# A change to a kernel

A Trainium2 kernel in raw Bass. Each change is traced through the code before it is run; then its result is given, and at the end why.

## The inputs

From the reference program:

~~~python
D_MODEL = 1024
BATCH = 1
SEQ = 512
DEPTH = 2
D_CONV = D_MODEL
CONV_WIDTH = 3
RET_HEADS = 4
RET_QK_DIM = 128
RET_V_DIM = 256
RET_QK = RET_HEADS * RET_QK_DIM
RET_V = RET_HEADS * RET_V_DIM
CHUNK = 128
ROPE_BASE = 10000.0
D_FF = 4 * D_MODEL
EPS = 1e-6
MAX_START = 1024
IN_SIZES = (D_CONV, D_CONV, D_CONV, RET_QK, RET_QK, RET_V, RET_V, D_MODEL, D_MODEL)
D_IN = 3 * D_CONV + 2 * RET_QK + 2 * RET_V + 2 * D_MODEL
DEPTH_2 = 1
GRID_W = 64
CTX_LEN = 256
N_MIXERS = 2
N_MOD = 6
NORM_EPS = 1e-6
NA_HEADS = 16
NA_HEAD_DIM = D_MODEL // NA_HEADS
NA_WIN_H = 8
NA_WIN_W = 16
HY_FILTER_WIDTH = 64
HY_EMB_DIM = 33
HY_BANDS = (HY_EMB_DIM - 1) // 2
HY_SHORT_WIDTH = 3
HY_DECAY_TARGET = 1e-2
HY_SHORT_DECAY_PCT = 0.3
HY_LONG_DECAY_PCT = 1.5
D_FF_2 = 2816
FFN_CONV_WIDTH = 3
_drawn_inputs = setup_inputs
def setup_inputs(seed=0):
    out = dict(first_inputs(seed))
    for name, value in second_inputs(seed + 1).items():
        if name != "x":
            out[name + "_2"] = value
    return out
def setup_inputs(seed=0):
    import zlib
    import numpy as np
    out = dict(_drawn_inputs(seed))
    spreads = {}
    factors = {'ret_norm': 6.576,
     'norm_final': 2.727,
     'l0_norm1_2': 7.842,
     'l0_na_q_gain_2': 8.0,
     'l0_na_k_gain_2': 8.0,
     'l0_na_rpb_2': 8.0,
     'l0_ffn_conv_b_2': 31.567,
     'l0_norm2_2': 8.0}
    for name, (base, spread) in spreads.items():
        noise = np.random.default_rng([zlib.crc32(name.encode()), seed]).standard_normal(out[name].shape)
        drawn = base * np.exp(spread * noise) if base else spread * noise
        out[name] = __import__('jax').numpy.asarray(drawn.astype(out[name].dtype))
    for name, factor in factors.items():
        out[name] = (out[name] * factor).astype(out[name].dtype)
    return out
~~~

## The kernel

This version passes the check below. Parts that the changes do not touch are left out, as marked.

~~~python
from contextlib import ExitStack
import numpy as np
import concourse.bass as bass
from concourse import mybir
F32 = mybir.dt.float32
F32R = mybir.dt.float32r
I32 = mybir.dt.int32
ACT = mybir.ActivationFunctionType
ALU = mybir.AluOpType
AX_X = mybir.AxisListType.X
P = 128
D = 1024
DT = D // P
S = 512
DEPTH = 2
EPS = 1e-6
RING = 4
BLK = DT * P
RH, RQK, RV = 4, 128, 256
# ... lines 20 to 22 left out
FF_GROUPS = FF // D
V_WIDE = 512
V_TILES = D // V_WIDE
QK_JOBS = 2 * RH
V_JOBS = RH * RV // P
G_JOBS = RH * RV // P
PAIR_JOBS = 2 * DT
CONV_JOBS = 3 * DT
O_JOBS = DT
JOB_V = 0
JOB_QK = JOB_V + V_JOBS
JOB_G = JOB_QK + QK_JOBS
JOB_RET = JOB_G + G_JOBS
JOB_CONV = JOB_RET + PAIR_JOBS
JOB_MIX = JOB_CONV + CONV_JOBS
JOB_O = JOB_MIX + PAIR_JOBS
JOB_FF = JOB_O + O_JOBS
FF_GROUP_JOBS = 2 * DT
LAYER_JOBS = JOB_FF + FF_GROUPS * FF_GROUP_JOBS
# ... lines 42 to 44 left out
TILE_OG = TILE_QK + QK_JOBS
# ... lines 46 to 53 left out
EV_MIX = EV_CONV + DT
EV_FF = EV_MIX + DT
EV_LAYER = EV_FF + FF_GROUPS * DT
# ... lines 57 to 65 left out
GRID_W, GRID_H = 64, S // 64
NH, HD = 16, 64
WIN = 16
CT = CTX // P
TILES = NH // 2
# ... lines 71 to 79 left out
HEAD_KEYS = S + CTX
# ... lines 81 to 95 left out
ATT_JOB = DEPTH * LAYER_JOBS
ATT_ROUND = ATT_JOB // RING
ATT_JOBS = 3 * TILES
WO_JOB = ATT_JOB + ATT_JOBS
WO_ROUND = WO_JOB // RING
WO_AHEAD = 4
FF2_ROUND = WO_ROUND + DT // RING
ATT_TILE = DEPTH * LAYER_TILES
ATT_EV = DEPTH * EV_LAYER
SH1, SC1, G1, SH2, SC2, G2 = range(6)
PAR_NORM1 = 0
PAR_NORM2 = PAR_NORM1 + DT
# ... lines 108 to 114 left out
PAR_KG = PAR_QG + 1
# ... lines 116 to 129 left out
def build(nc, x, ctx_in, weights, mod_weights, params, positions, decay, key_mask, rpb, block_ones, ident, out):
    ROUNDS = weights.shape[0] // RING
# ... lines 132 to 134 left out
    with ctx:
        sem = lambda name: ctx.enter_context(nc.semaphore(name))
        KB = 1024
# ... lines 138 to 148 left out
        w_raw = at("w_raw", 144 * KB, [RING, BLK])
        w_hi = at("w_hi", 160 * KB, [RING, BLK], F32R)
        w_lo = at("w_lo", 176 * KB, [RING, BLK], F32R)
# ... lines 152 to 207 left out
        w_hi_ready = sem("w_hi_ready")
        w_lo_ready = sem("w_lo_ready")
# ... lines 210 to 213 left out
        ss_ready = sem("ss_ready")
# ... lines 215 to 283 left out
        def job_of(T, kind):
            return ATT_JOB + 3 * T + ("k", "q", "v").index(kind)
# ... lines 286 to 292 left out
        def _(sp):
# ... lines 294 to 296 left out
            for q in range(RING):
                sp.dma_start(w_raw[:, q, :], weights[q]).then_inc(w_loaded[q], 16)
            def load_rounds(first, last):
                with sp.Fori(first, last) as i:
                    for q in range(RING):
                        sp.wait_ge(w_lo_ready, i * RING + (q - RING + 1))
                        sp.dma_start(w_raw[:, q, :], weights[i * RING + q]).then_inc(w_loaded[q], 16)
            load_rounds(1, ATT_ROUND)
            sp.wait_ge(jobs_done, ATT_JOB - FF_GROUP_JOBS + RING)
            sp.dma_start(ctx_sb[:, :, :], ctx_in).then_inc(ctx_loaded, 16)
            def load(n):
                sp.wait_ge(w_lo_ready, n - RING + 1)
                sp.dma_start(w_raw[:, n % RING, :], weights[n]).then_inc(w_loaded[n % RING], 16)
            def load_reach(head):
                if head + 2 < NH:
                    sp.wait_ge(bias_ready, head + 1)
                    sp.dma_start(toeplitz[:, head % 2, :], rpb[head + 2]).then_inc(toep_loaded[head % 2], 16)
            for n in range(ATT_JOB, ATT_JOB + 2 * RING - 1):
                load(n)
            for T in range(TILES):
                n = ATT_JOB + 3 * T + 2 * RING - 1
                load(n)
                load_reach(2 * T)
                load(n + 1)
                load_reach(2 * T + 1)
                load(n + 2)
            load(WO_JOB + 2 * RING - 1)
            load_rounds(WO_ROUND + 2, ROUNDS)
            for m in range(DT):
                sp.wait_ge(bank_free, ROUNDS * RING - DT + RING + m + 1)
                sp.dma_start(out[:, m, :], X[:, m, :]).then_inc(out_stored, 16)
# ... lines 328 to 342 stand in the diff
                pool.wait_ge(toep_loaded[head % 2], (head // 2 + 1) * 16)
                if head >= BIAS_SLOTS:
                    T, a = divmod(head - BIAS_SLOTS, 2)
                    pool.wait_ge(min_ready, 2 * STEPS * T + 2 * (STEPS - 1) + a + 1)
                for kind in range(3):
                    n = REAL_KEYS[kind]
                    o = (head % BIAS_SLOTS) * BIAS_LEN + kind * KEYS + REAL[kind].start
                    t = TOEPLITZ_OFF[kind]
                    last = nc.gpsimd.tensor_tensor(
# ... lines 352 to 369 stand in the diff
                for a, (l, r) in enumerate(((0, 0), (0, 1), (1, 0))):
                    mm = nc.tensor.matmul(dst, w[l], xs[r], start=start and a == 0, stop=stop and a == 2)
                return mm
            def job(n, q, hi, lo, tiles, kt=DT):
                pe.wait_ge(w_lo_ready, n + 1)
                pe.wait_ge(bank_free, n + 1)
                for k in range(kt):
                    if tiles is not None:
                        pe.wait_ge(tiles_ready, tiles + (k + 1))
                    mm = product(ps[:, q, :], (w_hi[:, q, k * P:(k + 1) * P], w_lo[:, q, k * P:(k + 1) * P]),
                                 (hi[:, k, :], lo[:, k, :]), k == 0, k == kt - 1)
                mm.then_inc(jobs_done, 1)
            def jobs(n0, count, hi, lo, tiles, kt=DT, before=None):
                with pe.Fori(0, count // RING) as i:
                    for q in range(RING):
                        if before is not None and q == 0:
                            pe.wait_ge(*before)
                        job(n0 + i * RING + q, q, hi, lo, tiles, kt)
            def norm_sum(v):
                pe.wait_ge(ss_ready, v + 1)
                nc.tensor.matmul(ps[:, NORM_BANK, :], ones[:, :], E[:, SUMSQ, :], start=True,
                                 stop=True).then_inc(ms_ready, 1)
            def value_jobs(n0, tiles):
                pe.wait_ge(bank_free, n0 + RING)
                for i in range(V_JOBS // RING):
                    for q in range(RING):
                        pe.wait_ge(w_lo_ready, n0 + i * RING + (q + 1))
                        for kk in range(V_TILES):
                            k = q * V_TILES + kk
                            pe.wait_ge(tiles_ready, tiles + (k + 1))
                            for t in range(TOK):
                                mm = product(ps[:, i * TOK + t, :],
                                             (H_hi[:, k, t * P:(t + 1) * P], H_lo[:, k, t * P:(t + 1) * P]),
                                             [w[:, q, kk * V_WIDE:(kk + 1) * V_WIDE] for w in (w_hi, w_lo)],
# ... lines 404 to 445 left out
            for L in range(DEPTH):
                n = L * LAYER_JOBS
                tiles = L * LAYER_TILES
                norm_sum(2 * L)
                value_jobs(n + JOB_V, tiles + TILE_H)
                jobs(n + JOB_QK, QK_JOBS, H_hi, H_lo, tiles + TILE_H)
                attention(L)
                jobs(n + JOB_G, G_JOBS, H_hi, H_lo, tiles + TILE_H, before=(dev_ready, L * RH + RH))
                with pe.Fori(0, PAIR_JOBS // RING) as i:
                    for q in range(RING):
                        if q % 2 == 0:
                            job(n + JOB_RET + i * RING + q, q, H_hi, H_lo, tiles + TILE_H)
                        else:
                            job(n + JOB_RET + i * RING + q, q, C_hi, C_lo, tiles + TILE_OG)
                jobs(n + JOB_CONV, CONV_JOBS, H_hi, H_lo, tiles + TILE_H)
                with pe.Fori(0, PAIR_JOBS // RING) as i:
                    for q in range(RING):
                        if q % 2 == 0:
                            job(n + JOB_MIX + i * RING + q, q, H_hi, H_lo, tiles + TILE_H)
                        else:
                            job(n + JOB_MIX + i * RING + q, q, B_hi, B_lo, tiles + TILE_BZ)
                jobs(n + JOB_O, O_JOBS, A_hi, A_lo, tiles + TILE_MIX)
                norm_sum(2 * L + 1)
                with pe.Fori(0, FF_GROUPS // 2) as g2:
                    for half, (hi, lo) in enumerate(((A_hi, A_lo), (C_hi, C_lo))):
                        g = g2 * 2 + half
                        ng = n + JOB_FF + g2 * (2 * FF_GROUP_JOBS) + half * FF_GROUP_JOBS
                        jobs(ng, DT, H_hi, H_lo, tiles + TILE_H2)
                        jobs(ng + DT, DT, hi, lo, tiles + TILE_FF + g2 * (2 * DT) + half * DT)
# ... lines 475 to 488 left out
            def weight_tiles(n, k):
                q = n % RING
                return w_hi[:, q, k * P:(k + 1) * P], w_lo[:, q, k * P:(k + 1) * P]
            def dense(T, kind, first, last):
                n = job_of(T, kind)
                if first == 0:
                    pe.wait_ge(w_lo_ready, n + 1)
# ... lines 496 to 501 left out
                for k in range(first, last):
# ... lines 503 to 506 left out
                if last == DT:
                    mm.then_inc(jobs_done, 1)
            def dense_ctx(T, kind):
                n = job_of(T, kind)
                pe.wait_ge(w_lo_ready, n + 1)
# ... lines 512 to 548 left out
            def scores(g):
# ... lines 550 to 556 left out
                first = (T % 2) * HEAD_KEYS + KEY0[i]
                for a, (l, r) in enumerate(((0, 0), (0, 1), (1, 0))):
                    for head in range(2):
                        rows = slice(HD * head, HD * head + HD)
                        mm = nc.tensor.matmul(
                            ps[:, SCORE_BANKS[head], :], (q_hi, q_lo)[l][rows, T % 2, i * P:(i + 1) * P],
                            (k_hi, k_lo)[r][rows, first:first + 2 * step].rearrange("p (a n) -> p a n", n=step)[:, :, 0:KEYS],
# ... lines 564 to 592 left out
            def output(m, first, last):
                if first == 0:
                    pe.wait_ge(w_lo_ready, WO_JOB + m + 1)
                    if m == 0:
                        pe.wait_ge(sq_ready["q"], TILES)
                    else:
                        pe.wait_ge(vt_ready, 2 * TILES)
                    if m == 3:
                        pe.wait_ge(v_ready, 2 * TILES)
                for k in range(first, last):
                    pe.wait_ge(o_split, k + 1)
                    mm = product(ps[:, m, :], weight_tiles(WO_JOB + m, k), (A_hi[:, k, :], A_lo[:, k, :]),
                                 k == 0, k == DT - 1)
                if last == DT:
# ... lines 607 to 626 left out
            for t in range(TILES):
                T, after = t + 1, t + 2
                for p in range(STEPS):
                    g = STEPS * t + p
                    turn(g, 0)
                    if T < TILES:
# ... lines 633 to 636 left out
                    if after < TILES:
# ... lines 638 to 641 left out
                    if t == TILES - 2 and p == 2:
                        output(0, 0, 2)
                    if t == TILES - 2 and p == 3:
                        output(0, 5, 6)
                        output(1, 0, 1)
                    if t == TILES - 1 and p == 0:
                        output(1, 4, 6)
                    if t == TILES - 1 and p == 1:
                        output(2, 3, 5)
                    if t == TILES - 1 and p >= 2:
                        output(3, 2 * p - 2, 2 * p)
                    turn(g, 1)
                    if g + 1 < TILES * STEPS:
# ... lines 655 to 657 left out
                    if T < TILES:
# ... lines 659 to 667 left out
                    if after < TILES:
# ... lines 669 to 679 left out
                    if t == TILES - 2 and p == 2:
                        output(0, 2, 5)
                        turn_values(T, 1)
                    if t == TILES - 2 and p == 3:
                        output(1, 1, 4)
                    if t == TILES - 1 and p == 0:
                        output(2, 0, 3)
                    if t == TILES - 1 and p == 1:
# ... lines 688 to 693 left out
            jobs(WO_JOB + WO_AHEAD, DT - WO_AHEAD, A_hi, A_lo, None)
            norm_sum(2 * DEPTH + 2)
            n, tile = FF2_ROUND * RING, ATT_TILE + 2 * DT
            for g, kt in enumerate(FF2_GROUPS):
                hi, lo = ((A_hi, A_lo), (B_hi, B_lo))[g % 2]
                jobs(n, 2 * kt, H_hi, H_lo, ATT_TILE + DT)
                jobs(n + 2 * kt, DT, hi, lo, tile, kt)
                n += 2 * kt + DT
                tile += kt
        @block.scalar
        def _(act):
            act.dma_start(par[:, :], params).then_inc(par_loaded, 16)
            act.dma_start(z_pos[:, :], positions).then_inc(par_loaded, 16)
            def ahead(r, q):
                s = (q + RING - 1) % RING
                m = r if q == 0 else r + 1
                if isinstance(m, int) and m >= ROUNDS:
# ... lines 711 to 713 left out
                nc.scalar.activation(w_hi[:, s, :], w_raw[:, s, :], ACT.Copy).then_inc(w_hi_ready, 1)
            def ahead_at(n):
                ahead(n // RING if n % RING == RING - 1 else n // RING - 1, (n + 1) % RING)
            def phase(r0, rounds, epilogue=None, per_body=1):
                with act.Fori(0, rounds // per_body) as i:
# ... lines 719 to 735 left out
            def first_high(q):
                act.wait_ge(w_loaded[q], 16)
                nc.scalar.activation(w_hi[:, q, :], w_raw[:, q, :], ACT.Copy).then_inc(w_hi_ready, 1)
# ... lines 739 to 757 left out
            for L in range(DEPTH):
                r = L * (LAYER_JOBS // RING)
                high_parts(2 * L)
                phase(r + JOB_V // RING, 1)
# ... lines 762 to 765 left out
                phase(r + JOB_V // RING + 1, (V_JOBS + QK_JOBS) // RING - 1)
# ... lines 767 to 775 left out
                phase(r + JOB_G // RING, G_JOBS // RING,
                      lambda r, i, s: evacuate(r, s, ACT.Sigmoid, Bf[:, s, :]))
                phase(r + JOB_RET // RING, PAIR_JOBS // RING, gates(Bf))
# ... lines 779 to 781 left out
                phase(r + JOB_CONV // RING, CONV_JOBS // RING, conv_in, per_body=3)
                phase(r + JOB_MIX // RING, PAIR_JOBS // RING, gates(Cf))
                phase(r + JOB_O // RING, O_JOBS // RING)
                root(2 * L + 1)
                high_parts(2 * L + 1)
                with act.Fori(0, FF_GROUPS) as g:
                    rg = r + JOB_FF // RING + g * (FF_GROUP_JOBS // RING)
                    act.wait_ge(mod_used, L * FF_GROUPS + g + 1)
                    act.dma_start(mod_w[:, :, :], mod_weights[L * FF_GROUPS + g]).then_inc(mod_loaded, 16)
                    phase(rg, DT // RING, lambda r, i, s: evacuate(r, s, ACT.Relu, E[:, s, :]))
                    phase(rg + DT // RING, DT // RING)
# ... lines 793 to 795 left out
            act.wait_ge(jobs_done, ATT_JOB + RING)
# ... lines 797 to 815 left out
            def projected(T, kind):
                if kind == "kc":
                    return ps[:, CTX_BANK, 0:CTX], k_lo_f[:, (T % 2) * HEAD_KEYS + S:(T % 2 + 1) * HEAD_KEYS]
                if kind == "k":
                    return ps[:, job_of(T, kind) % 2, :], k_lo_f[:, (T % 2) * HEAD_KEYS:(T % 2) * HEAD_KEYS + S]
                return ps[:, job_of(T, kind) % 2, :], q_lo_f[:, T % 2, :]
            def squares(T, kind):
# ... lines 823 to 825 left out
                else:
                    act.wait_ge(jobs_done, job_of(T, kind) + RING + 1)
# ... lines 828 to 852 left out
            ahead_at(ATT_JOB + 3)
# ... lines 854 to 860 left out
            ahead_at(ATT_JOB + 4)
            ahead_at(ATT_JOB + 5)
# ... lines 863 to 870 left out
            for t in range(TILES):
                T, after = t + 1, t + 2
                for p in range(STEPS):
                    g = STEPS * t + p
                    copy_turned(g, 0)
                    if p == 3 and after < TILES:
# ... lines 877 to 879 left out
                    if p == 1 and T < TILES:
                        if t == 0:
                            act.wait_ge(ctx_mm, 2)
                        ahead_at(job_of(after, "k"))
                    if g + 1 < TILES * STEPS:
                        for head in range(2):
                            exponential(g + 1, head)
                        if p == 0 and T < TILES:
# ... lines 888 to 890 left out
                    if p == 0 and T < TILES:
                        head_roots(T, "q")
                    if p == 3 and after < TILES:
                        head_roots(after, "kc")
                        head_roots(after, "k")
                    if T < TILES and p == 1:
                        ahead_at(job_of(after, "k") + 1)
                    if T < TILES and p == 2:
                        ahead_at(job_of(after, "k") + 2)
                    if t == TILES - 2 and p == 3:
                        ahead_at(WO_JOB + 3)
            for n in range(WO_JOB + RING, WO_JOB + DT + RING - 1):
# ... lines 903 to 905 left out
            r, m0 = FF2_ROUND, 0
            for g, kt in enumerate(FF2_GROUPS):
                def gate(r, i, s):
# ... lines 909 to 913 left out
                    m = i * 2 + (m0 + t)
# ... lines 915 to 917 left out
                phase(r, 2 * kt // RING, gate)
                if g < len(FF2_GROUPS) - 1:
                    phase(r + 2 * kt // RING, DT // RING)
                else:
                    for k in range(DT):
                        ahead(ROUNDS - DT // RING + k // RING, k % RING)
                r += (2 * kt + DT) // RING
                m0 += kt
        @block.vector
        def _(dve):
            fence = dve.drain
            V = nc.vector
            def split(whole, hi, lo, ready=tiles_ready):
                fence()
# ... lines 932 to 937 stand in the diff
                dve.wait_ge(jobs_done, r * RING + (q + 1 + RING))
            def sum_squares(m, first):
                fence()
                V.tensor_tensor(E[:, 0, :], X[:, m, :], X[:, m, :], ALU.mult)
                fence()
# ... lines 943 to 956 stand in the diff
                scaled(0)
# ... lines 958 to 964 stand in the diff
                add = V.tensor_tensor(X[:, m, :], X[:, m, :], ps[:, q, :], ALU.add)
                add.then_inc(bank_free, 1)
                if squares:
                    return sum_squares(m, first)
            V.memset(ones[:, :], 1.0)
            V.memset(eps[:, :], EPS)
            def add_square(m):
                fence()
                if m == 0:
                    return V.tensor_copy(E[:, SUMSQ, :], Hf[:, 0, :])
                return V.tensor_tensor(E[:, SUMSQ, :], E[:, SUMSQ, :], Hf[:, m, :], ALU.add)
            def rope_angles():
                dve.wait_ge(par_loaded, 32)
                V.tensor_copy(Cf[:, 0, :], z_pos[:, :])
# ... lines 979 to 995 left out
                                           op0=ALU.mult, op1=ALU.add)
                    fence()
                    if which == 0:
                        V.tensor_scalar(Cf[:, 2, :], Cf[:, 2, :], HALF_PI, None, ALU.add)
                        fence()
                    V.tensor_scalar(Cf[:, 4 + which, :], Cf[:, 2, :], PI_LOW, -PI_LOW, ALU.min, ALU.max)
                fence()
                V.tensor_scalar(Cf[P // 2:P, 5, :], Cf[P // 2:P, 5, :], -1.0, None, ALU.mult).then_inc(angles_ready, 1)
            pair_sum = lambda dst, a, b: V.tensor_tensor(Hf[:, dst:dst + 2, :], Hf[:, a:a + 2, :], Hf[:, b:b + 2, :], ALU.add)
            dve.wait_ge(x_squared, 2)
            pair_sum(0, 0, 2)
            dve.wait_ge(x_squared, X_PARTS)
            pair_sum(4, 4, 6)
            fence()
# ... lines 1010 to 1025 stand in the diff
                        fence()
                        V.tensor_scalar(small[:, 2:4], small[:, 0:2], -1.0 / RV, None, ALU.mult)
                        fence()
                        for h in range(2):
                            last = V.tensor_scalar(Cf[:, 0, h * RV:(h + 1) * RV], bank[:, h, :],
                                                   small[:, 2 + h:3 + h], None, ALU.add)
                        if i == 0:
# ... lines 1033 to 1042 stand in the diff
                        V.tensor_tensor(Cf[:, 0, :], ps[:, q, :], rope[:, 0, :], ALU.mult)
                        V.tensor_tensor(Cf[half:P, 1, :], ps[0:half, q, :], rope[0:half, 1, :], ALU.mult)
                        V.tensor_tensor(Cf[0:half, 1, :], ps[half:P, q, :], rope[half:P, 1, :],
                                        ALU.mult).then_inc(bank_free, 1)
                        fence()
# ... lines 1048 to 1053 stand in the diff
                    dve.wait_ge(sc_ready, L * (RH * TOK) + (u + 1))
                    if u >= 3:
                        dve.wait_ge(pv_done, L * (RH * TOK) + (u - 2))
                    V.tensor_tensor(st_tmp[:, u % 2, 0:n], ps[:, RET_BANKS[u % 3], 0:n], decay_sb[:, h, 0:n], ALU.mult)
                    split(st_tmp[:, u % 2, 0:n], ST[:, u % 3, 0, 0:n], ST[:, u % 3, 1, 0:n], st_ready)
                for i in range(G_JOBS // RING):
                    for q in range(RING):
                        m = i * RING + q
                        if m % 2 == 0:
                            dve.wait_ge(dev_ready, L * RH + (m // 2 + 1))
                            V.reciprocal(Af[:, m // 2, :], Af[:, m // 2, :])
                        fence()
                        dve.wait_ge(ev_ready, L * EV_LAYER + (EV_G + m + 1))
                        V.tensor_tensor(Bf[:, 4, :], Bf[:, q, :], ps[:, q, :], ALU.mult).then_inc(bank_free, 1)
                        V.scalar_tensor_tensor(out=Bf[:, 5, :], in0=Clf[:, m, :], scalar=column(PAR_RET + m, L),
                                               in1=Af[:, m // 2, :], op0=ALU.mult, op1=ALU.mult)
# ... lines 1070 to 1081 stand in the diff
                        s = 3 * t
                        rs = lambda s: r + JOB_CONV // RING + i * 3 + s // RING
                        m = i * RING + t
                        dve.wait_ge(ev_ready, L * EV_LAYER + i * RING + (EV_CONV + t + 1))
                        job_done(rs(s + 1), (s + 1) % RING)
                        V.tensor_tensor(z[:, t % 2, 2:S + 2], Cf[:, s % RING, :], ps[:, (s + 1) % RING, :],
                                        ALU.mult).then_inc(bank_free, 2)
                        fence()
                        V.tensor_scalar(Cf[:, 4, :], z[:, t % 2, 2:S + 2], column(PAR_CONV + 2 * DT, L, m), None, ALU.mult)
                        fence()
                        V.scalar_tensor_tensor(out=Cf[:, 5, :], in0=z[:, t % 2, 1:S + 1],
                                               scalar=column(PAR_CONV + DT, L, m), in1=Cf[:, 4, :],
                                               op0=ALU.mult, op1=ALU.add)
                        fence()
                        V.scalar_tensor_tensor(out=Cf[:, 4, :], in0=z[:, t % 2, 0:S],
# ... lines 1097 to 1106 stand in the diff
                        dve.wait_ge(ev_ready, L * EV_LAYER + i * 2 + (EV_MIX + q // 2 + 1))
                        job_done(r + JOB_MIX // RING + i, q + 1)
                        V.tensor_tensor(Cf[:, 4, :], Cf[:, q, :], ps[:, q + 1, :], ALU.mult).then_inc(bank_free, 2)
# ... lines 1110 to 1127 stand in the diff
                    for who, tiles, acc in ((1, MOD_CTX, ctx_acc[:, :, :]), (0, MOD_GROUP, mod_w[:, :, 0:P])):
                        if k == 0:
                            step = V.tensor_scalar(acc, mod_w[:, 0:tiles, 0:P], cond[:, 0, who:who + 1], None, ALU.mult)
                            fence()
                        else:
                            step = V.scalar_tensor_tensor(out=acc, in0=mod_w[:, 0:tiles, k * P:(k + 1) * P],
# ... lines 1134 to 1155 stand in the diff
                                par[:, bass.ds(lanes + PAR_BMOD, 2 * MOD_LAYER)], ALU.add)
                lanes = L * (2 * DT)
                V.tensor_tensor(mod_ctx[:, bass.ds(lanes, 2 * DT)], ps[:, MOD_BANK, 2 * MOD_LAYER:2 * MOD_LAYER + 2 * DT],
                                par[:, bass.ds(lanes + PAR_BCTX, 2 * DT)], ALU.add)
            def by_column(ap):
                return ap.rearrange("p (r c) -> p c r", c=GRID_W)
            def in_columns(ap):
                return ap.rearrange("p (c r) -> p c r", r=GRID_H)
            for a, (which, who, gain) in enumerate(((SC1, 0, PAR_N1), (SC1, 1, PAR_N1), (SC2, 0, PAR_N2))):
                fence()
                tiles = MOD_CTX if which < 2 else MOD_REST
                V.scalar_tensor_tensor(out=gains[:, a * DT:(a + 1) * DT].rearrange("p (g s) -> p g s", s=tiles),
                                       in0=all_of(which, who), scalar=1.0,
                                       in1=par[:, gain:gain + DT].rearrange("p (g s) -> p g s", s=tiles),
                                       op0=ALU.add, op1=ALU.mult)
# ... lines 1171 to 1174 left out
            for m in range(DT + 1):
# ... lines 1176 to 1179 left out
                if m:
                    dve.wait_ge(xn_squared, m)
                    last = add_square(m - 1)
            last.then_inc(ss_ready, 1)
            dve.wait_ge(ctx_squared, 1)
            V.tensor_reduce(ctx_sum[:, :], ctx_sq[:, :, :].rearrange("p k t -> p t k"), AX_X,
                            ALU.add).then_inc(ctx_ss_ready, 1)
            def adaptive(v, gain0, shift, columns_order):
                dve.wait_ge(rt_ready, v + 1)
                V.reciprocal(E[:, ROOT, :], E[:, ROOT, :])
                fence()
                def scaled(m):
                    src, rstd, dst = X[:, m, :], E[:, ROOT, :], Hlf[:, m, :]
                    if columns_order:
# ... lines 1194 to 1200 stand in the diff
                                           op1=ALU.subtract).then_inc(tiles_ready, 1)
                scaled(0)
# ... lines 1203 to 1209 stand in the diff
            fence()
            for m in range(DT + 1):
                if m < DT:
                    V.scalar_tensor_tensor(out=HC_lo_f[:, m, :], in0=ctx_sb[:, m, :],
                                           scalar=gains[:, DT + m:DT + m + 1], in1=ctx_root[:, :],
                                           op0=ALU.mult, op1=ALU.mult).then_inc(hc_scaled, 1)
                if m:
                    dve.wait_ge(hc_high, m)
                    V.scalar_tensor_tensor(out=HC_lo[:, m - 1, :], in0=HC_lo_f[:, m - 1, :],
                                           scalar=vector(SH1, m - 1, 1), in1=HC_hi[:, m - 1, :].bitcast(F32),
                                           op0=ALU.add, op1=ALU.subtract).then_inc(hc_ready, 1)
            V.memset(bias[:, BIAS_SLOTS * BIAS_LEN:], 0.0)
            for slot in range(BIAS_SLOTS):
                V.memset(bias[:, slot * BIAS_LEN + REAL[0].stop:slot * BIAS_LEN + KEYS], MASKED)
# ... lines 1224 to 1226 left out
            def item_parts(T, kind):
                if kind == "q":
                    return [x[:, T % 2, :] for x in (q_lo_f, q_hi, q_lo)]
                first = (T % 2) * HEAD_KEYS + (S if kind == "kc" else 0)
                return [x[:, first:first + (CTX if kind == "kc" else S)] for x in (k_lo_f, k_hi, k_lo)]
            def item_scaled(T, kind):
                root, gain = {"kc": (sq_kc, par[:, PAR_KG:PAR_KG + 1]), "k": (sq_k, par[:, PAR_KG:PAR_KG + 1]),
# ... lines 1234 to 1239 left out
                V.scalar_tensor_tensor(out=whole, in0=whole, scalar=gain, in1=root[:, :], op0=ALU.mult, op1=ALU.mult)
            def item_split(T, kind):
                whole, hi, lo = item_parts(T, kind)
                split(whole, hi, lo, item_ready[kind])
# ... lines 1244 to 1258 left out
            def values_out(T):
                n = job_of(T, "v")
                dve.wait_ge(jobs_done, n + RING + 1)
                V.tensor_copy(vt[:, :], ps[:, n % 2, :]).then_inc(vt_ready, 1)
                dve.wait_ge(ctx_mm, 2 * T + 2)
                V.tensor_copy(vt_ctx[:, :], ps[:, CTX_BANK, CTX:2 * CTX]).then_inc(vt_ready, 1)
            def values_turned(T, part):
                first, count = 4 * part, 4 - part
                dve.wait_ge(v_mm, 2 * T + part + 1)
                V.tensor_copy(v_sb[:, T % 2, first:first + count, :].rearrange("p a v -> p (a v)"),
                              ps[:, SUM_BANK, 0:count * P]).then_inc(v_ready, 1)
            def output(T):
                dve.wait_ge(weighed, 2 * T + 2)
                V.tensor_copy(A_hi[:, T, :], ps[:, OUT_BANK, :])
# ... lines 1273 to 1285 stand in the diff
            for t in range(TILES):
                T = t + 1
                for p in range(STEPS):
                    g = STEPS * t + p
                    if T < TILES:
                        if p == 0:
                            item_scaled(T, "kc")
                            item_split(T, "kc")
                    if g + 1 < TILES * STEPS:
# ... lines 1295 to 1300 stand in the diff
                        if p == 0:
# ... lines 1302 to 1312 stand in the diff
            for i in range(DT // RING):
                for q in range(RING):
                    m = i * RING + q
                    job_done(WO_ROUND + i, q)
# ... lines 1317 to 1327 stand in the diff
                    for t in range(2):
                        m = i * 2 + (m0 + t)
                        col = lambda tap: par[:, bass.ds(m + (PAR_CONV2 + tap * FF2_T), 1)]
                        fence()
                        dve.wait_ge(ev_ready, m * 2 + (ATT_EV + 1))
                        V.tensor_scalar(conv[:, t, :], gated[:, t, 1:S + 1], col(1), None, ALU.mult)
                        fence()
                        V.scalar_tensor_tensor(out=conv[:, t, :], in0=gated[:, t, 0:S], scalar=col(0), in1=conv[:, t, :],
                                               op0=ALU.mult, op1=ALU.add)
                        fence()
                        V.scalar_tensor_tensor(out=conv[:, t, :], in0=gated[:, t, 2:S + 2], scalar=col(2),
                                               in1=conv[:, t, :], op0=ALU.mult, op1=ALU.add).then_inc(conv_ready, 1)
                        dve.wait_ge(ev_ready, m * 2 + (ATT_EV + 2))
                        job_done(r + i, 2 * t + 1)
# ... lines 1342 to 1349 stand in the diff
                        job_done(r + i, q)
# ... lines 1351 to 1357 stand in the diff
def columns(v):
    return np.ascontiguousarray(v.reshape(-1, P).T)
def hybrid_stream(w_in, w_conv_out, w_ret_out, w_o, w_up, w_down):
    t = tiles_of(w_in)
    conv_b, conv_c, conv_u = t[0:DT], t[DT:2 * DT], t[2 * DT:3 * DT]
    at = 3 * DT
    qk = t[at:at + QK_JOBS]
    v = w_in[:, (at + QK_JOBS) * P:(at + QK_JOBS + V_JOBS) * P]
    v = v.reshape(-1, V_TILES, P, V_JOBS * P // V_WIDE, V_WIDE).transpose(3, 0, 2, 1, 4).reshape(-1, P, D)
    g = t[at + QK_JOBS + V_JOBS:at + QK_JOBS + V_JOBS + G_JOBS]
    gate_a, gate_b = t[-2 * DT:-DT], t[-DT:]
    both = lambda *parts: np.stack(parts, 1).reshape(-1, P, D)
    blocks = [v, qk, g, both(gate_b, tiles_of(w_ret_out)), both(conv_c, conv_u, conv_b),
              both(gate_a, tiles_of(w_conv_out)), tiles_of(w_o)]
# ... lines 1372 to 1381 left out
def attention_stream(w_qkv, w_o, w_up, w_down):
# ... lines 1383 to 1389 left out
    for kt in FF2_GROUPS:
        blocks.append(np.stack([g[m:m + kt], a[m:m + kt]], 1).reshape(-1, P, D))
        down = tiles_of(w_down[m * P:(m + kt) * P])
        blocks.append(np.pad(down, ((0, 0), (0, 0), (0, D - down.shape[2]))))
        m += kt
    return np.concatenate(blocks)
def key_masks():
    masks = []
    for tile, kind in ((0, 0), (1, 1), (3, 2)):
        qc = tile * (P // GRID_H) + np.arange(P) // GRID_H
        kc = (KEY0[tile] + np.arange(KEYS)) // GRID_H
        first = np.clip(qc - WIN // 2, 0, GRID_W - WIN)[:, None]
        masks.append(np.where((kc >= first) & (kc < first + WIN), 0.0, MASKED)[:, REAL[kind]])
# ... lines 1403 to 1454 left out
~~~

## The check

Each version is built for the chip and then run in the instruction-level simulator with its race detector on. The run must end, and the outputs must be finite and agree with the reference within bounds. A version can fail by a data race, a semaphore race, a deadlock, NaN or inf, wrong values, a read of memory that it has not written, or a refusal by the build. The simulator fills memory that was never written with NaN and refuses most reads of bytes that still belong to an earlier tile.

## Change 1, to the kernel above

~~~diff
--- before.py
+++ after.py
@@ -328,15 +328,6 @@
             sp.wait_ge(out_stored, 16 * DT)
         @block.gpsimd
         def _(pool):
-            def low(n, q):
-                pool.wait_ge(w_hi_ready, n + 1)
-                nc.gpsimd.tensor_tensor(w_lo[:, q, :], w_raw[:, q, :], w_hi[:, q, :].bitcast(F32),
-                                        ALU.subtract).then_inc(w_lo_ready, 1)
-            def low_rounds(first, last):
-                with pool.Fori(first, last) as i:
-                    for q in range(RING):
-                        low(i * RING + q, q)
-            low_rounds(0, ATT_ROUND)
             def head_biases(head):
                 if head < 2:
                     pool.wait_ge(bias_cleared, 1)
@@ -352,18 +343,9 @@
                         bias[:, o:o + n], mask_sb[:, MASK_OFF[kind]:MASK_OFF[kind] + n],
                         toeplitz[:, head % 2, t:t + n], ALU.subtract)
                 last.then_inc(bias_ready, 1)
-            for n in range(ATT_JOB, ATT_JOB + 3):
-                low(n, n % RING)
             pool.wait_ge(late_loaded, 16 * LATE)
-            for T in range(TILES):
-                n = ATT_JOB + 3 * T + 3
-                low(n, n % RING)
-                head_biases(2 * T)
-                low(n + 1, (n + 1) % RING)
-                head_biases(2 * T + 1)
-                low(n + 2, (n + 2) % RING)
-            low(WO_JOB + 3, 3)
-            low_rounds(WO_ROUND + 1, ROUNDS)
+            for head in range(NH):
+                head_biases(head)
         @block.tensor
         def _(pe):
             def product(dst, w, xs, start, stop):
@@ -932,6 +914,12 @@
                 V.tensor_copy(hi, whole)
                 fence()
                 V.tensor_tensor(lo, whole, hi.bitcast(F32), ALU.subtract).then_inc(ready, 1)
+            def low(n, q):
+                dve.wait_ge(w_hi_ready, n + 1)
+                V.tensor_tensor(w_lo[:, q, :], w_raw[:, q, :], w_hi[:, q, :].bitcast(F32),
+                                ALU.subtract).then_inc(w_lo_ready, 1)
+            def low_at(n):
+                low(n, n % RING)
             def column(base, L, m=0):
                 return par[:, bass.ds(L * PAR_LAYER + m + base, 1)]
             def job_done(r, q):
@@ -943,14 +931,14 @@
                 if first:
                     return V.tensor_copy(E[:, SUMSQ, :], E[:, 0, :])
                 return V.tensor_tensor(E[:, SUMSQ, :], E[:, SUMSQ, :], E[:, 0, :], ALU.add)
-            def norm(v, gain):
+            def norm(v, gain, first_lows=False):
                 dve.wait_ge(rt_ready, v + 1)
                 V.reciprocal(E[:, ROOT, :], E[:, ROOT, :])
                 fence()
                 def scaled(m):
                     V.scalar_tensor_tensor(out=Hlf[:, m, :], in0=X[:, m, :], scalar=gain(m),
                                            in1=E[:, ROOT, :], op0=ALU.mult, op1=ALU.mult).then_inc(h_scaled, 1)
-                def low(m):
+                def low_part(m):
                     dve.wait_ge(h_high, v * DT + (m + 1))
                     V.tensor_tensor(H_lo[:, m, :], Hlf[:, m, :], H_hi[:, m, :].bitcast(F32),
                                     ALU.subtract).then_inc(tiles_ready, 1)
@@ -958,7 +946,9 @@
                 for m in range(DT):
                     if m + 1 < DT:
                         scaled(m + 1)
-                    low(m)
+                    low_part(m)
+                    if first_lows and m in (1, 4):
+                        low_at(m // 3 + 1)
             def add_to_stream(r, i, q, squares=False, first=False):
                 job_done(r, q)
                 m = i * RING + q
@@ -1010,16 +1000,21 @@
             pair_sum(0, 0, 4)
             fence()
             V.tensor_tensor(E[:, SUMSQ, :], Hf[:, 0, :], Hf[:, 1, :], ALU.add).then_inc(ss_ready, 1)
+            low_at(0)
             for L in range(DEPTH):
                 r = L * (LAYER_JOBS // RING)
-                norm(2 * L, lambda m: column(PAR_NORM1 + m, L))
+                n = L * LAYER_JOBS
+                norm(2 * L, lambda m: column(PAR_NORM1 + m, L), L == 0)
                 if L == 0:
                     rope_angles()
                     dve.wait_ge(cond_sig, 1)
                     V.tensor_tensor(cond[:, :, :].rearrange("p k c -> p (k c)"), cond[:, :, :].rearrange("p k c -> p (k c)"),
                                     par[:, PAR_COND:PAR_COND + 2 * DT], ALU.mult)
                 for i in range(V_JOBS // RING):
-                    job_done(r + (JOB_V // RING + i), RING - 1)
+                    for q in range(RING):
+                        job_done(r + (JOB_V // RING + i), q)
+                        if i == 0 or q in (1, 2):
+                            low_at(n + (q + 3 if i == 0 else 8 + q))
                     for t in range(TOK):
                         bank = ps[:, i * TOK + t, :].rearrange("p (h v) -> p h v", v=RV)
                         V.tensor_reduce(small[:, 0:2], bank, AX_X, ALU.add)
@@ -1033,10 +1028,12 @@
                             last.then_inc(bank_free, 2)
                         cols = slice(i * 512, (i + 1) * 512)
                         split(Cf[:, 0, :], V_hi[:, t, cols], V_lo[:, t, cols])
+                        if t % 2:
+                            low_at(n + 7 + 4 * i + t // 2)
                 fence()
                 dve.wait_ge(sines_ready, 2)
                 dve.wait_ge(decay_loaded, 16)
-                with dve.Fori(0, QK_JOBS // RING) as i:
+                for i in range(QK_JOBS // RING):
                     for q in range(RING):
                         job_done(r + JOB_QK // RING + i, q)
                         half = P // 2
@@ -1048,6 +1045,8 @@
                         m = i * RING + q
                         V.tensor_tensor(Alf[:, m, :], Cf[:, 0, :], Cf[:, 1, :], ALU.add)
                         split(Alf[:, m, :], A_hi[:, m, :], A_lo[:, m, :])
+                        if m < 6:
+                            low_at(n + 13 + m)
                 for u in range(RH * TOK):
                     h, j = divmod(u, TOK)
                     n = S - j * P
@@ -1070,12 +1069,15 @@
                         fence()
                         V.tensor_tensor(Clf[:, m, :], Bf[:, 4, :], Bf[:, 5, :], ALU.mult)
                         split(Clf[:, m, :], C_hi[:, m, :], C_lo[:, m, :])
+                        low_at(n + JOB_G + m + 3)
                 with dve.Fori(0, PAIR_JOBS // RING) as i:
                     for q in range(0, RING, 2):
                         dve.wait_ge(ev_ready, L * EV_LAYER + i * 2 + (EV_RET + q // 2 + 1))
                         job_done(r + JOB_RET // RING + i, q + 1)
                         V.tensor_tensor(Alf[:, i * 2 + q // 2, :], Bf[:, q, :], ps[:, q + 1, :],
                                         ALU.mult).then_inc(bank_free, 2)
+                        for s in (q, q + 1):
+                            low(i * RING + (n + JOB_RET + s + 3), (s + 3) % RING)
                 V.memset(z[:, :, 0:2], 0.0)
                 with dve.Fori(0, DT // RING) as i:
                     for t in range(RING):
@@ -1097,10 +1099,13 @@
                                                scalar=column(PAR_CONV, L, m), in1=Cf[:, 5, :],
                                                op0=ALU.mult, op1=ALU.add)
                         fence()
+                        for a in (s, s + 1):
+                            low(i * (3 * RING) + (n + JOB_CONV + a + 3), (a + 3) % RING)
                         job_done(rs(s + 2), (s + 2) % RING)
                         V.tensor_tensor(Blf[:, m, :], Cf[:, 4, :], ps[:, (s + 2) % RING, :],
                                         ALU.mult).then_inc(bank_free, 1)
                         split(Blf[:, m, :], B_hi[:, m, :], B_lo[:, m, :])
+                        low(i * (3 * RING) + (n + JOB_CONV + s + 5), (s + 5) % RING)
                 with dve.Fori(0, PAIR_JOBS // RING) as i:
                     for q in range(0, RING, 2):
                         m = i * 2 + q // 2
@@ -1110,18 +1115,23 @@
                         fence()
                         V.tensor_tensor(Alf[:, m, :], Cf[:, 4, :], Alf[:, m, :], ALU.add)
                         split(Alf[:, m, :], A_hi[:, m, :], A_lo[:, m, :])
+                        for s in (q, q + 1):
+                            low(i * RING + (n + JOB_MIX + s + 3), (s + 3) % RING)
                 for i in range(O_JOBS // RING):
                     for q in range(RING):
                         last = add_to_stream(r + (JOB_O // RING + i), i, q, True, i == 0 and q == 0)
-                last.then_inc(ss_ready, 1)
+                        if i * RING + q == DT - 1:
+                            last.then_inc(ss_ready, 1)
+                        low_at(n + JOB_O + i * RING + q + 3)
                 norm(2 * L + 1, lambda m: column(PAR_NORM2 + m, L))
-                def ff_up(n_ev, hi, lo, lo_f):
+                def ff_up(n_ev, ng, hi, lo, lo_f):
                     with dve.Fori(0, DT // RING) as i:
                         for q in range(RING):
                             m = i * RING + q
                             dve.wait_ge(ev_ready, n_ev + i * RING + (q + 1))
                             V.tensor_tensor(lo_f[:, m, :], E[:, q, :], ps[:, q, :], ALU.mult).then_inc(bank_free, 1)
                             split(lo_f[:, m, :], hi[:, m, :], lo[:, m, :])
+                            low(i * RING + (ng + q + 3), (q + 3) % RING)
                 def mod_step(g, k):
                     if k == 0:
                         dve.wait_ge(mod_loaded, (L * FF_GROUPS + g + 1) * 16)
@@ -1134,22 +1144,24 @@
                                                           scalar=cond[:, k, who:who + 1], in1=acc,
                                                           op0=ALU.mult, op1=ALU.add)
                     return step
-                def ff_down(rg, g):
+                def ff_down(rg, ng, g):
                     last_group = g == FF_GROUPS - 1
                     for m in range(DT):
                         step = mod_step(g, m)
                         if m == DT - 1:
                             step.then_inc(mod_summed, 1)
                         last = add_to_stream(rg + m // RING, m // RING, m % RING, last_group, m == 0)
+                        if last_group and m == DT - 1:
+                            last.then_inc(ss_ready, 1)
+                        low_at(ng + m + 3)
                         if not last_group:
                             fence()
-                    if last_group:
-                        last.then_inc(ss_ready, 1)
                 for g in range(FF_GROUPS):
                     rg = r + (JOB_FF + g * FF_GROUP_JOBS) // RING
-                    ff_up(L * EV_LAYER + (EV_FF + g * DT),
+                    ng = n + JOB_FF + g * FF_GROUP_JOBS
+                    ff_up(L * EV_LAYER + (EV_FF + g * DT), ng,
                           *((A_hi, A_lo, Alf) if g % 2 == 0 else (C_hi, C_lo, Clf)))
-                    ff_down(rg + DT // RING, g)
+                    ff_down(rg + DT // RING, ng + DT, g)
                 dve.wait_ge(mod_used, L * FF_GROUPS + (FF_GROUPS + 1))
                 lanes = L * (2 * MOD_LAYER)
                 V.tensor_tensor(mod[:, bass.ds(lanes, 2 * MOD_LAYER)], ps[:, MOD_BANK, 0:2 * MOD_LAYER],
@@ -1194,7 +1206,7 @@
                         src, rstd, dst = by_column(src), by_column(rstd), in_columns(dst)
                     V.scalar_tensor_tensor(out=dst, in0=src, scalar=gains[:, gain0 + m:gain0 + m + 1], in1=rstd,
                                            op0=ALU.mult, op1=ALU.mult).then_inc(h_scaled, 1)
-                def low(m):
+                def low_part(m):
                     dve.wait_ge(h_high, (v - 1) * DT + (m + 1))
                     V.scalar_tensor_tensor(out=H_lo[:, m, :], in0=Hlf[:, m, :], scalar=vector(shift, m),
                                            in1=H_hi[:, m, :].bitcast(F32), op0=ALU.add,
@@ -1203,7 +1215,7 @@
                 for m in range(DT):
                     if m + 1 < DT:
                         scaled(m + 1)
-                    low(m)
+                    low_part(m)
             adaptive(2 * DEPTH + 1, 0, SH1, True)
             dve.wait_ge(ctx_rt_ready, 1)
             V.reciprocal(ctx_root[:, :], ctx_root[:, :])
@@ -1273,13 +1285,16 @@
                 fence()
                 V.tensor_tensor(A_lo[:, T, :], ps[:, OUT_BANK, :], A_hi[:, T, :].bitcast(F32),
                                 ALU.subtract).then_inc(o_split, 1)
+            low_at(ATT_JOB + 3)
             for kind in ("k", "q"):
                 item_scaled(0, kind)
                 item_split(0, kind)
             item_scaled(0, "kc")
             item_split(0, "kc")
             values_out(0)
+            low_at(ATT_JOB + 4)
             values_turned(0, 0)
+            low_at(ATT_JOB + 5)
             values_turned(0, 1)
             least(0)
             inverses(0)
@@ -1295,6 +1310,10 @@
                         least(g + 1)
                     if T < TILES and p == 2:
                         values_turned(T, 0)
+                    if T < TILES and p == 3:
+                        low_at(job_of(t + 2, "v"))
+                    if t == TILES - 1 and p == 0:
+                        low_at(WO_JOB + 3)
                     if g + 1 < TILES * STEPS:
                         inverses(g + 1)
                     if T < TILES:
@@ -1302,11 +1321,13 @@
                             item_scaled(T, "k")
                             item_split(T, "k")
                         if p == 1:
+                            low_at(job_of(t + 2, "k"))
                             values_out(T)
                             item_scaled(T, "q")
                             item_split(T, "q")
                         if p == 2:
                             values_turned(T, 1)
+                            low_at(job_of(t + 2, "q"))
                     if p == 3:
                         output(t)
             dve.sem_inc(bank_free, ATT_JOBS)
@@ -1317,11 +1338,14 @@
                     V.scalar_tensor_tensor(out=by_column(X[:, m, :]), in0=in_columns(ps[:, q, :]), scalar=vector(G1, m),
                                            in1=by_column(X[:, m, :]), op0=ALU.mult, op1=ALU.add).then_inc(bank_free, 1)
                     last = sum_squares(m, m == 0)
-            last.then_inc(ss_ready, 1)
+                    if m == DT - 1:
+                        last.then_inc(ss_ready, 1)
+                    else:
+                        low_at(WO_JOB + m + RING)
             V.memset(gated[:, :, 0:1], 0.0)
             V.memset(gated[:, :, S + 1:S + 2], 0.0)
             adaptive(2 * DEPTH + 2, 2 * DT, SH2, False)
-            r, m0 = FF2_ROUND, 0
+            r, m0, n = FF2_ROUND, 0, FF2_ROUND * RING
             for g, kt in enumerate(FF2_GROUPS):
                 hi, lo, lo_f = ((A_hi, A_lo, Alf), (B_hi, B_lo, Blf))[g % 2]
                 with dve.Fori(0, 2 * kt // RING) as i:
@@ -1342,8 +1366,11 @@
                         k = i * 2 + t
                         V.tensor_tensor(lo_f[:, k, :], conv[:, t, :], ps[:, 2 * t + 1, :], ALU.mult).then_inc(bank_free, 2)
                         split(lo_f[:, k, :], hi[:, k, :], lo[:, k, :])
+                        for a in (2 * t, 2 * t + 1):
+                            low(i * RING + (n + a + 3), (a + 3) % RING)
                 r += 2 * kt // RING
                 m0 += kt
+                n += 2 * kt
                 for i in range(DT // RING):
                     for q in range(RING):
                         m = i * RING + q
@@ -1351,7 +1378,10 @@
                         add = V.scalar_tensor_tensor(out=X[:, m, :], in0=ps[:, q, :], scalar=vector(G2, m),
                                                      in1=X[:, m, :], op0=ALU.mult, op1=ALU.add)
                         add.then_inc(bank_free, 1)
+                        if n + m + 3 < ROUNDS * RING:
+                            low_at(n + m + 3)
                 r += DT // RING
+                n += DT
 def tiles_of(w):
     k, m = w.shape
     return w.reshape(k // P, P, m // P, P).transpose(2, 1, 0, 3).reshape(m // P, P, k)
~~~

### Trace

1. Hunks in order.
   - Pool: `low`, `low_rounds` and every call are removed. Only `late_loaded` and the 16 `head_biases` remain.
   - DVE: new `low(n, q)` waits `w_hi_ready >= n + 1`, writes `w_lo[:, q, :]` and increments `w_lo_ready`. `low_at(n)` uses slot `n % RING`.
   - `norm`: inner `low` renamed `low_part`; lows 1 and 2 added when `first_lows`.
   - Start and V section: `low_at(0)`, `n = L * LAYER_JOBS`, a `job_done` per q, and lows.
   - QK: `Fori` becomes a Python loop, with lows 13+m for m < 6.
   - G, RET, CONV, MIX, O, FF up and FF down: lows at offset +3 from `n` or `ng`; the `ss_ready` increments move into the loops.
   - Second block: `low_part` in `adaptive`; lows for the attention jobs, the WO jobs and the FF2 groups, the last with its own `n`.

2. Operand legality of the new DVE instruction. It subtracts `w_hi[:, q, :].bitcast(F32)` from `w_raw` into an F32R tile, all in SBUF and all 128 partitions. `split` already does an F32R subtract on the same engine. Both inputs start at partition 0, so the two-quadrant hang in the Trainium skill's VectorE page does not apply. This closes.

3. Does the rename leave a stale caller? In `norm` the calls become `low_part(m)`, and `low_at` resolves to the outer `low`. `adaptive` is renamed the same way. No shadowing of `low` is left.

4. Numbering at the start, L = 0.
   - `low_at(0)`; then `m // 3 + 1` gives 1 for m=1 and 2 for m=4.
   - V, i=0: q=0..3 gives n+3..n+6; t=1 gives n+7; t=3 gives n+8.
   - V, i=1: q=1,2 gives n+9, n+10; t=1 gives n+11; t=3 gives n+12.
   - QK: m=0..5 gives n+13..n+18.
   The sequence is contiguous from 0 to 18.

5. Can these lows block the DVE against PE? Low 12, at i=1, t=3, reuses the slot of job 8. Job 8 needs `w_lo_ready >= 9`, met by low 8, and `bank_free >= 9`. The i=0 trips add `then_inc(bank_free, 2)` four times on top of RING, which is 12. Low 18 at m=5 reuses job 14's slot, and job 14 needs job 10's bank, already evacuated at m=2. The per-q `job_done` in V relies on PE incrementing `jobs_done` per q, and that line is left out. Nothing printed contradicts it.

6. Next come the lows of the G section, `low_at(n + JOB_G + m + 3)`. JOB_G = 8 + 8 = 16, so m=0 should give 19 for L = 0. What value does `n` hold there? Between the QK loop and the G loop, inside the same `for L in range(DEPTH)` body, stands the unchanged loop
   `for u in range(RH * TOK):`
   `h, j = divmod(u, TOK)`
   `n = S - j * P`.
   It is a Python loop in the same function, so it rebinds the `n` that the change introduced with `n = L * LAYER_JOBS`. It uses that `n` as the width of `st_tmp[:, u % 2, 0:n]`. TOK is 4, since four 128-token tiles make S = 512.

7. Value after the loop: the last u is 15, so j = 3 and n = 512 - 3 * 128 = 128. No printed line sets `n` back before G: the hunk there adds only the low, and no loop header rebinds `n`. Lines 1070 to 1081 stand in the diff too, and show RET without an assignment.

8. Following it through, for L = 0, G, m = 0:
   - The call becomes `low_at(128 + 16 + 0 + 3)`, that is job 147, slot 147 % 4 = 3.
   - DVE executes `dve.wait_ge(w_hi_ready, 148)`.
   - At this point `w_lo_ready` is 19 (jobs 0 to 18).
   - PE G job 19 executes `pe.wait_ge(w_lo_ready, 20)` and stops. Only DVE now increments `w_lo_ready`, because the Pool lows are gone.
   - SP loads job n only after `w_lo_ready >= n - 3`. Job 23 needs 20, so no block past 22 is loaded.
   - ACT raises `w_hi_ready` once per block. The highest loaded block is 22, which bounds the count at 23.
   - 148 is never met. DVE waits on ACT, ACT on PE and SP, and both of those on `w_lo_ready` from DVE.

9. Could some other increment rescue it? `w_hi_ready` is incremented in `first_high` and in `ahead`, each once per block as printed. The `ahead` epilogues belong to jobs PE cannot reach. The wait stays open on every schedule.

10. The remaining places, briefly. `n` stays 128 for RET, CONV, MIX, O and `ng`, so each would have the same offset if reached. The moved `ss_ready` increments attach to the same last instruction as before.

11. Attention lows. `low_at(job_of(t + 2, "k"))` for t=6 gives job ATT_JOB+24 = WO_JOB, followed by +1 and +2; WO_JOB+3 comes at t=7, p=0. ACT issues the matching `ahead_at` calls no later than the exponentials that DVE's `inverses` follow. The `dense` lines of PE there are left out, so their order stays open. The WO lows run WO+4 to WO+10, and FF2 restarts `n` at FF2_ROUND * RING = WO+8 with lows from +3, contiguous.

12. Removed Pool ordering. `head_biases` could now run ahead of the weight stream, but heads 0 and 1 wait `bias_cleared`, which DVE raises after its memsets at the attention phase. Later heads follow them on the same queue and wait `toep_loaded` and, from head `BIAS_SLOTS` on, `min_ready`. `late_loaded` remains for the mask. No unordered access shows.

13. Weighing: the rebinding of `n` by `n = S - j * P` makes the first G-section low wait for `w_hi_ready` 148 when at most 23 can be reached. It is certain, it comes in layer 0 before any output, and it stops DVE, PE, ACT and SP together. No wrong slot is written first, since the wait stands before the write. The forecast is a hang.

Verdict before the run: it deadlocks (chance of passing: 3 in 100).

### Result

The version deadlocked.

~~~text
DeadlockException: Deadlock detected!
simulate(): machine quiescent with 7 timeline(s) still parked — deadlock:
  Core 0: ACT waits for PE, PE waits for DVE, DVE waits for ACT.
  The program has branches, so an instruction said to be still to come may never run.
  Core 0: ACT is stuck at I-8176 (Activation, kernel.py:708): jobs_done (Sem106) is 23 and must be >= 24. PE I-1022 (Matmult, kernel.py:353) adds 1 on each pass of its loop, and PE is stuck in that loop at I-1099; 139 more instructions would add to it.
  Core 0: PE is stuck at I-1099 (EventSemaphore, just before kernel.py:353): w_lo_ready (Sem105) is 19 and must be >= 20. DVE I-10574 (TensorTensor, kernel.py:919) would add 1, but DVE is stuck at it; 248 more instructions would add to it.
  Core 0: DVE is stuck at I-10574 (TensorTensor, kernel.py:919): w_hi_ready (Sem104) is 23 and must be >= 148. ACT I-8139 (Activation, kernel.py:696) adds 1 on each pass of its loop, and ACT is stuck in that loop at I-8176; 136 more instructions would add to it.
  Core 0: PL is stuck at I-333 (EventSemaphore, just before kernel.py:342): late_loaded (Sem138) is 0 and must be >= 48. ACT I-9128 (DMACopy, kernel.py:780) would add 16, but comes 371 instructions after I-8176, where ACT is stuck; 2 more instructions would add to it.
  Core 0: SP is stuck at I-14784 (FusedRegOps, just before kernel.py:303): w_lo_ready (Sem105) is 19 and must be >= 20. DVE I-10574 (TensorTensor, kernel.py:919) would add 1, but DVE is stuck at it; 248 more instructions would add to it.
~~~

## Trying a fix

Step 6 found this: `n = S - j * P` leaves `n` at 128, so DVE's first G low waits for `w_hi_ready` 148 against 23, while PE and SP need `w_lo_ready` 20 against 19. Renaming that width keeps the layer base for every later low, `ng` included.

~~~diff
--- before.py
+++ after.py
@@ -1050,10 +1050,11 @@
                 for u in range(RH * TOK):
                     h, j = divmod(u, TOK)
-                    n = S - j * P
+                    st_cols = S - j * P
                     dve.wait_ge(sc_ready, L * (RH * TOK) + (u + 1))
                     if u >= 3:
                         dve.wait_ge(pv_done, L * (RH * TOK) + (u - 2))
-                    V.tensor_tensor(st_tmp[:, u % 2, 0:n], ps[:, RET_BANKS[u % 3], 0:n], decay_sb[:, h, 0:n], ALU.mult)
-                    split(st_tmp[:, u % 2, 0:n], ST[:, u % 3, 0, 0:n], ST[:, u % 3, 1, 0:n], st_ready)
+                    V.tensor_tensor(st_tmp[:, u % 2, 0:st_cols], ps[:, RET_BANKS[u % 3], 0:st_cols],
+                                    decay_sb[:, h, 0:st_cols], ALU.mult)
+                    split(st_tmp[:, u % 2, 0:st_cols], ST[:, u % 3, 0, 0:st_cols], ST[:, u % 3, 1, 0:st_cols], st_ready)
                 for i in range(G_JOBS // RING):
                     for q in range(RING):
~~~

With the layer base kept in `n`, the lows run on from 19 in G through RET, CONV, MIX, O and the FF groups, and each layer ends with the next one's first three. The patch adds no instruction, count or space. The remaining risk is a second fault behind the first: the attention lows stand between `inverses`, `values_out` and `values_turned`, and the matching PE `dense` order is left out. The printed order supports a pass. Chance of passing: 80 in 100.

The patched version passed the check.

The run bears out that keeping the layer base in `n` ends the deadlock, and the attention lows that the forecast held open also pass; the patched version was not run on a chip. The patch cures the fault. It renames only a width, adds no wait, and gives up no part of the change. No other printed place rebinds the layer's `n` before its last use.

## Why change 1 failed

A Python loop body opens no scope, so an assignment in it rebinds the name for the rest of the function. Before the change this was harmless: no printed line used a layer base named `n` on the DVE, and the Pool numbered the layers' lows itself, in `low_rounds`.

The rule that decides it is the code's own semaphore arithmetic. A chip would hang too: the waits come from the code, and the Trainium skill's page on debugging hangs gives unsatisfiable semaphore waits as a cause.

The trace in hindsight. Steps 6 to 8 decided it, and they hold: the message confirms the bound on `w_hi_ready` and shows PE and SP waiting as step 8 said.

Step 5 rested on left-out lines for the per-q `jobs_done` increments and for the initial RING in `bank_free`. The failing run settles its doubt for layer 0, since all 19 lows completed. Step 11 left the PE order open, and step 12 took the raising of `bias_cleared` from a left-out line. The failing run did not reach those places; the patched version, which keeps the rest of the change as it was, passes through them, and settles them for the simulator only.

To carry over. When a change introduces a Python variable into a long builder function, search every line of that scope between its assignment and its last use for a rebinding of that name, in the unchanged code too. Where there is one, evaluate the first semaphore threshold or index that uses the name after it.
